# A change to a kernel

A Trainium2 kernel in Tile. Each change is traced through the code before it is run; then its result is given, and at the end why.

## The inputs

From the reference program:

~~~python
D_MODEL = 1024
BATCH = 1
SEQ = 512
DEPTH = 2
N_META = 16
NORM_EPS = 1e-6
CHUNK = 128
CONV_K = 4
N_BRANCH = 4
RWKV_WIDTH = D_MODEL
RWKV_HEAD = 64
RWKV_HEADS = RWKV_WIDTH // RWKV_HEAD
RWKV_W_RANK = 64
RWKV_A_RANK = 64
RWKV_G_RANK = 128
RWKV_V_RANK = 32
RWKV_LN_EPS = 64e-5
SSM_WIDTH = D_MODEL
SSM_HEAD = 64
SSM_HEADS = SSM_WIDTH // SSM_HEAD
SSM_GROUPS = 4
SSM_STATE = 128
RET_HEADS = 8
RET_QK_WIDTH = D_MODEL // 2
RET_V_WIDTH = D_MODEL
RET_QK_HEAD = RET_QK_WIDTH // RET_HEADS
RET_V_HEAD = RET_V_WIDTH // RET_HEADS
ROPE_BASE = 10000.0
LRU_WIDTH = D_MODEL
LRU_BLOCKS = 8
LRU_BLOCK = LRU_WIDTH // LRU_BLOCKS
LRU_C = 8.0
FFN_HIDDEN = -(-8 * D_MODEL // (3 * 256)) * 256
RWKV_SIZES = (RWKV_WIDTH, RWKV_WIDTH, RWKV_WIDTH, RWKV_W_RANK, RWKV_A_RANK, RWKV_G_RANK)
SSM_XBC = SSM_WIDTH + 2 * SSM_GROUPS * SSM_STATE
SSM_SIZES = (SSM_WIDTH, SSM_XBC, SSM_HEADS)
RET_SIZES = (RET_QK_WIDTH, RET_QK_WIDTH, RET_V_WIDTH, RET_V_WIDTH)
~~~

The reference program's inputs, by name, type and shape:

~~~text
x: float32 [1, 512, 1024]
meta: float32 [16, 1024]
norm_mix: float32 [2, 1024]
norm_ffn: float32 [2, 1024]
w_in: float32 [2, 1024, 15632]
rwkv_mu: float32 [2, 3328]
rwkv_w2: float32 [2, 64, 1024]
rwkv_a2: float32 [2, 64, 1024]
rwkv_g2: float32 [2, 128, 1024]
rwkv_vec: float32 [2, 6, 1024]
rwkv_rk: float32 [2, 16, 64]
rwkv_v0: float32 [1, 1024]
rwkv_v1: float32 [1, 1024, 32]
rwkv_v2: float32 [1, 32, 1024]
ssm_conv_w: float32 [2, 4, 2048]
ssm_conv_b: float32 [2, 2048]
ssm_dt_bias: float32 [2, 16]
ssm_a_log: float32 [2, 16]
ssm_d: float32 [2, 16]
ssm_norm: float32 [2, 1024]
lru_conv_w: float32 [2, 4, 1024]
lru_conv_b: float32 [2, 1024]
lru_w_gate: float32 [2, 2, 8, 128, 128]
lru_b_gate: float32 [2, 2, 1024]
lru_lambda: float32 [2, 1024]
w_branch: float32 [2, 4, 1024, 1024]
w_out: float32 [2, 1024, 1024]
w_ffn_in: float32 [2, 1024, 5632]
w_ffn_out: float32 [2, 2816, 1024]
final_norm: float32 [1024]
~~~

## The kernel

This version passes the check below. Parts that the changes do not touch are left out, as marked.

~~~python
import math
from contextlib import ExitStack
import numpy as np
import concourse.bacc as bacc
import concourse.bass as bass
import concourse.tile as tile
from concourse import mybir
from concourse.bass_utils import run_bass_kernel_spmd
F32 = mybir.dt.float32
F32R = mybir.dt.float32r
AF = mybir.ActivationFunctionType
ALU = mybir.AluOpType
PSUM = bass.MemoryType.PSUM
MUL, ADD, SUB, MIN, MAX = ALU.mult, ALU.add, ALU.subtract, ALU.min, ALU.max
DEPTH = 2
D = 1024
NT = 8
T = 528
H2 = 264
META = 16
FH = 2816
NF = FH // 128
C64 = 9
PAD = 48
TP = T + PAD
CL = 88
NC = 6
RWKV0, SSM0, RET0, LRU0, GATE0 = 0, 3328, 6416, 9488, 11536
PCOLS = [
# ... lines 30 to 33 left out
POFF, NPAR = {}, 0
# ... lines 35 to 37 left out
CCOLS = [("ident", 128), ("ones", 128), ("hb", 128), ("cent", 128), ("tri", 128), ("cau", 88),
         ("qdec", 4 * 88), ("kdec", 4 * 88), ("cdec", 4), ("cos", T), ("sin", T)]
COFF, NCST = {}, 0
# ... lines 41 to 43 left out
SOON = 1000
DENSE = 5.4
OTHERS = 8 * (2 * DENSE + 2.6) + DENSE + 4 * (6 * DENSE + 10.4) + 4 * (6 * DENSE + 14.3)
F1, F2, F3 = 48.0, 33.0, 170.0
UV = 2
GK = 2, 3, 3
NCST0 = COFF["qdec"]
def _constants():
    c = np.zeros((128, NCST), np.float32)
    def put(name, a):
        a = np.asarray(a)
        c[: a.shape[0], COFF[name]:COFF[name] + a.shape[1]] = a
# ... lines 56 to 73 left out
    put("cos", np.tile(np.cos(ang), (4, 1)))
    put("sin", np.tile(np.concatenate([-np.sin(ang), np.sin(ang)]), (2, 1)))
    return c
class _Em:
    def __init__(self, ctx, tc, io):
        self.ctx, self.tc, self.nc, self.io = ctx, tc, tc.nc, io
        self.reqs = []
        self.raws, self.nraw = [], 0
        self.wq = None
        self.dq = 0
    def pool(self, name, bufs, space=None, stack=None, side=None):
        kw = {} if space is None else {"space": space}
        if side:
            kw["side"] = side
        return (stack or self.ctx).enter_context(
            self.tc.tile_pool(name=name, bufs=bufs, reuse_waits="tile", **kw))
    def t(self, pool, cols, tag, bufs=None, dt=F32, parts=128):
        shape = [parts] + (list(cols) if isinstance(cols, (list, tuple)) else [cols])
        kw = {} if bufs is None else {"bufs": bufs}
        return pool.tile(shape, dt, tag=tag, name=tag, **kw)
    def soon(self):
        return self.tc.high_priority(offset=SOON)
# ... lines 96 to 111 left out
    def c(self, name, rows=slice(0, 128)):
        w = dict(CCOLS)[name]
        return self.cst[rows, COFF[name]:COFF[name] + w]
    def par(self, name, j=0, n=1, rows=slice(0, 128)):
        o = POFF[name] + j
        return self.pt[rows, o:o + n]
    def load_params(self, l):
        self.pt = self.t(self.cp, NPAR, "par")
        self.nc.sync.dma_start(out=self.pt, in_=self.io["par"][l])
# ... lines 121 to 130 left out
        def ts(out, in_, a, b):
            nc.vector.tensor_scalar(out=out, in0=in_, scalar1=a, scalar2=b, op0=MUL, op1=ADD)
# ... lines 133 to 166 left out
    def load_raw(self):
        raw = self.t(self.wp, [8, 128], "raw", bufs=3)
        self.nc.sync.dma_start(out=raw, in_=self.io["w"][self.nraw])
        self.nraw += 1
        self.raws.append(raw)
    def blocks8(self, reqs):
# ... lines 173 to 176 left out
        self.reqs.extend(reqs + [None] * (8 - len(reqs)))
        hi = self.t(self.wp, [8, 128], "whi", bufs=3, dt=F32R)
        lo = self.t(self.wp, [8, 128], "wlo", bufs=3, dt=F32R)
        n = len(reqs)
        with self.soon():
            nc.scalar.activation(hi[:, :n], raw[:, :n], AF.Copy)
            nc.vector.tensor_tensor(out=lo[:, :n], in0=raw[:, :n], in1=hi[:, :n].bitcast(F32), op=SUB)
        return hi, lo
    def wide(self, n=T):
        ps = self.t(self.psd, [2, 512], "d")
        return ps[:, :, :H2] if n == T else ps[:, 0:1, :n]
    def bank(self, pool):
        return self.t(pool, 512, "s")
    def dense(self, src, c0, X, nk=8, tok=0, n=T, ncol=128):
        nc = self.nc
        name, idx = src
        ps = self.wide(n)
        for k0 in range(0, nk, 8):
            ks = range(k0, min(nk, k0 + 8))
            hi, lo = self.blocks8([(name, idx, k * 128, c0, ncol) for k in ks])
            for k in ks:
                for w, xi in ((hi, 0), (hi, 1), (lo, 0)):
                    xv = v2(X[k][xi][:, tok:tok + n])
                    for h in range(xv.shape[1]):
                        nc.tensor.matmul(ps[:, h], w[:, k - k0], xv[:, h],
                                         start=(k == 0 and w is hi and xi == 0), stop=(k == nk - 1 and w is lo))
        return ps
    def dense_half(self, ws, X, nk, ts):
        ps = self.t(self.psd, [2, 512], "d")[:, 0, :ts.stop - ts.start]
        for k in range(nk):
            hi, lo = ws[k // 8]
            for w, xi in ((hi, 0), (hi, 1), (lo, 0)):
                self.nc.tensor.matmul(ps, w[:, k % 8], X[k][xi][:, ts],
                                      start=(k == 0 and w is hi and xi == 0), stop=(k == nk - 1 and w is lo))
        return ps
    def split(self, x, hpool, htag, ltag, bufs=None, n=T):
        nc = self.nc
        hi = self.t(hpool, T, htag, bufs=bufs, dt=F32R)[:, :n]
        lo = self.t(hpool, T, ltag, bufs=bufs, dt=F32R)[:, :n]
        nc.scalar.activation(hi, x, AF.Copy)
        nc.vector.tensor_tensor(out=lo, in0=x, in1=hi.bitcast(F32), op=SUB)
        return hi, lo
    def halves(self, pool, pairs, use, rows=128):
        n = pairs[0][1].shape[-1]
        w = H2 if n == T else n
        for o in range(0, n, w):
            ps = self.bank(pool)[:rows, :w]
            for i, (lhsT, rhs) in enumerate(pairs):
                self.nc.tensor.matmul(ps, lhsT, rhs[:, o:o + w], start=(i == 0), stop=(i == len(pairs) - 1))
            with self.soon():
                use(ps, slice(o, o + w))
    def norm_begin(self, wname, n):
        self.nw, self.nn, self.nacc = wname, n, None
        self.U = []
    def norm_add(self, j, s, split=True, eng=None):
# ... lines 232 to 234 left out
        if split:
            hi = self.t(self.hp, T, "hh", dt=F32R)[:, :n]
            lo = self.t(self.hp, T, "hl", dt=F32R)[:, :n]
            nc.scalar.activation(hi, s, AF.Copy, scale=self.par(self.nw, j))
            nc.vector.scalar_tensor_tensor(out=lo, in0=s, scalar=self.par(self.nw, j), in1=hi.bitcast(F32),
                                           op0=MUL, op1=SUB)
            self.U.append((hi, lo))
        sq = self.t(self.np, T, "nsq", bufs=3)[:, :n]
        nc.scalar.activation(sq, s, AF.Square)
# ... lines 244 to 246 left out
    def norm_end(self):
        r = self.nr = self.t(self.np, T, "nr")[:, :self.nn]
        with self.soon():
            self.halves(self.psm, [(self.c("ones"), self.nacc)], lambda ps, ts: self.nc.scalar.activation(
                r[:, ts], ps, AF.Ln, bias=self.bias[1e-6], scale=1.0 / D))
            self.nc.scalar.activation(r, r, AF.Exp, scale=-0.5)
    def normed(self, j, s):
        y = self.t(self.np, T, "nhn", bufs=2)[:, :self.nn]
        self.nc.vector.scalar_tensor_tensor(out=y, in0=s, scalar=self.par(self.nw, j), in1=self.nr, op0=MUL, op1=MUL)
        return y
    def conv(self, ps, p, tag, wcol, stride, bcol, j, bufs=None):
        nc = self.nc
        xc = self.t(p, T + 3, tag, bufs=bufs)
        nc.gpsimd.memset(xc[:, T:T + 3], 0.0)
        with self.soon():
            nc.scalar.activation(v2(xc[:, :T]), ps, AF.Identity, bias=self.par(bcol, j),
                                 scale=self.par(wcol, 3 * stride + j))
            for d in (1, 2, 3):
                nc.vector.scalar_tensor_tensor(out=v2(xc[:, d:d + T]), in0=ps,
                                               scalar=self.par(wcol, (3 - d) * stride + j),
                                               in1=v2(xc[:, d:d + T]), op0=MUL, op1=ADD)
        return xc[:, :T]
# ... lines 269 to 274 left out
        ps = self.dense(("w_in", l), LRU0 + j * 128, X)
# ... lines 276 to 308 left out
    def ret_consts(self, p):
        n = NCST - NCST0
        self.rc = self.t(p, n, "rc", bufs=1)
        self.nc.gpsimd.dma_start(out=self.rc, in_=self.io["cst"][:, NCST0:])
    def rcc(self, name, rows=slice(0, 128)):
        o, w = COFF[name] - NCST0, dict(CCOLS)[name]
        return self.rc[rows, o:o + w]
    def rope(self, ps, p, tag, dec, j):
# ... lines 317 to 319 left out
        with self.soon():
            nc.scalar.activation(v2(x), ps, AF.Copy)
        for b in range(4):
            o = (b ^ 1) * 32
# ... lines 324 to 328 left out
        nc.vector.tensor_tensor(
            out=r.rearrange("p (c x) -> p c x", c=NC), in0=x.rearrange("p (c x) -> p c x", c=NC),
            in1=self.rcc(dec)[:, j * CL:(j + 1) * CL].unsqueeze(1).broadcast_to([128, NC, CL]), op=MUL)
        return r
    def transposes(self, src, use):
        nc = self.nc
        k = src.shape[0]
        for a in range(2):
            ps = self.bank(self.psm)[:CL, :3 * k]
            for c in range(3):
                o = (3 * a + c) * CL
                nc.tensor.transpose(ps[:, c * k:c * k + k], src[:, o:o + CL], self.c("ident")[:k, :k])
            with self.soon():
                use(ps, a)
    def ret(self, l, j, X, p, out):
# ... lines 344 to 350 left out
        for e in range(2):
            ps = self.dense(src, RET0 + 1024 + (2 * j + e) * 128, X)
            v = self.t(p, T, "rv", bufs=2)
            with self.soon():
                nc.scalar.activation(v2(v), ps, AF.Copy)
            vs.append(v)
            yield DENSE
# ... lines 358 to 366 left out
        def halfview(t, a):
            return t[:, 3 * a:3 * a + 3].rearrange("p c x -> p (c x)")
        self.transposes(kr, lambda ps, a: nc.scalar.activation(halfview(kT, a), ps, AF.Copy))
        vTs, scs = [], []
        for e in range(2):
            vT = self.t(p, [NC, 128], f"vT{e}", parts=CL)
            self.transposes(vs[e], lambda ps, a: nc.scalar.activation(halfview(vT, a), ps, AF.Copy))
            vTs.append(vT)
            sc = self.t(p, T, f"sc{e}", parts=CL)
            hr = slice(e * 64, e * 64 + 64)
            for a in range(2):
# ... lines 378 to 382 left out
                with self.soon():
                    nc.vector.tensor_tensor(
                        out=sc[:, a * H2:(a + 1) * H2].rearrange("p (c x) -> p c x", c=3),
                        in0=ps.rearrange("p (c x) -> p c x", c=3),
                        in1=self.c("cau", slice(0, CL)).unsqueeze(1).broadcast_to([CL, 3, CL]), op=MUL)
            scs.append(sc)
            yield 2.2
        R = self.t(p, [NC, 128], "R")
# ... lines 391 to 426 left out
    def group(self, fs, after=False):
        for i, f in enumerate(fs):
            ins = f()
            ins = getattr(ins, "ins", ins)
            if i or after:
                self.tc.add_manual_dep(
                    ins, self.glast.name,
                    mybir.DependencyInfo(mybir.DependencyClass.NoSync, mybir.DependencyReason.DATA),
                    reason="accumulation groups of one bank")
            self.glast = ins
    def ssm_common(self, l, X):
        with ExitStack() as st:
            yield from self._ssm_common(l, X, self.pool("dt", 1, stack=st), self.cp)
    def _ssm_common(self, l, X, p, keep):
        nc = self.nc
        ps = self.dense(("w_in", l), SSM0 + 3072, X, ncol=16)
# ... lines 443 to 460 left out
        self.een = self.t(keep, [16, NC], "een", bufs=1)
        nc.gpsimd.dma_start(out=self.een, in_=end.unsqueeze(0).broadcast_to([128, 16, NC]))
        pt = self.bank(self.psm)
        for i, a in enumerate((ac2, dt)):
# ... lines 465 to 478 left out
    def ssm_xbc(self, l, m, X, p, tag):
        nc = self.nc
        ps = self.dense(("w_in", l), SSM0 + 1024 + m * 128, X)
        xc = self.conv(ps, p, tag, "scw", 16, "scb", m)
        th = self.t(p, T, "M", bufs=3)
        nc.scalar.activation(th, xc, AF.Tanh, scale=0.5)
        nc.vector.scalar_tensor_tensor(out=xc, in0=th, scalar=1.0, in1=xc, op0=ADD, op1=MUL)
        return xc
    def ssm(self, l, g, X, p, out):
# ... lines 488 to 506 left out
        for a in range(2):
# ... lines 508 to 511 left out
            with self.soon():
                nc.vector.scalar_tensor_tensor(
                    out=cbm[:, a * H2:(a + 1) * H2].rearrange("p (c x) -> p c x", c=3),
                    in0=ps.rearrange("p (c x) -> p c x", c=3), scalar=0.25,
                    in1=self.c("cau", slice(0, CL)).unsqueeze(1).broadcast_to([CL, 3, CL]), op0=MUL, op1=MUL)
        BT = self.t(p, [NC, 128], "BT", parts=CL)
        self.transposes(Bs, lambda ps, a: nc.scalar.activation(
            BT[:, 3 * a:3 * a + 3].rearrange("p c x -> p (c x)"), ps, AF.Copy, scale=0.5))
        xdt = self.t(p, [NC, 4, 64], "xdt", parts=CL)
        for e in range(2):
            self.transposes(xs[e], lambda ps, a: nc.vector.tensor_tensor(
                out=xdt[:, 3 * a:3 * a + 3, 2 * e:2 * e + 2, :],
                in0=ps.rearrange("p (c h x) -> p c h x", c=3, h=2),
                in1=self.dtT[:, 3 * a:3 * a + 3, 4 * g + 2 * e:4 * g + 2 * e + 2].unsqueeze(3)
                .broadcast_to([CL, 3, 2, 64]), op=MUL))
        yield 4.0
        S = self.t(p, [NC, 256], "S")
        nc.gpsimd.memset(S[:, 0], 0.0)
        for c in range(NC - 1):
            xde = self.t(p, [4, 64], "xde", bufs=2, parts=CL)
            nc.vector.tensor_tensor(out=xde, in0=xdt[:, c], in1=self.dec[:, c, hs].unsqueeze(2)
                                    .broadcast_to([CL, 4, 64]), op=MUL)
            ps = self.bank(self.psm)[:, :256]
            nc.tensor.matmul(ps, BT[:, c], xde.rearrange("p h x -> p (h x)"), start=True, stop=True)
            with self.soon():
                if c == 0:
                    nc.vector.tensor_copy(S[:, 1], ps)
                else:
                    nc.vector.tensor_tensor(out=S[:, c + 1].rearrange("p (h x) -> p h x", h=4),
                                            in0=S[:, c].rearrange("p (h x) -> p h x", h=4),
                                            in1=self.een[:, hs, c:c + 1].broadcast_to([128, 4, 64]), op=MUL)
                    nc.vector.tensor_tensor(out=S[:, c + 1], in0=S[:, c + 1], in1=ps, op=ADD)
        yield 2.5
        ys = []
        for e in range(2):
# ... lines 547 to 549 left out
            for i in range(2):
                acb = self.t(p, T, "acb")
                nc.gpsimd.dma_start(out=acb, in_=self.acd[h0 + i:h0 + i + 1].broadcast_to([128, T]))
                M = self.t(p, T, "M", bufs=3, parts=CL)
                nc.vector.tensor_tensor(
                    out=M.rearrange("p (c x) -> p c x", c=NC), in0=acb[:CL].rearrange("p (c x) -> p c x", c=NC),
                    in1=self.acT[:, :, h0 + i:h0 + i + 1].broadcast_to([CL, NC, CL]), op=SUB)
                nc.scalar.activation(y[i * 64:i * 64 + 64], acb[i * 64:i * 64 + 64], AF.Exp,
                                     bias=self.bias[math.log(0.5)][i * 64:i * 64 + 64])
                nc.vector.tensor_scalar(out=M, in0=M, scalar1=0.0, scalar2=None, op0=MIN)
                nc.scalar.activation(M, M, AF.Exp)
                nc.vector.tensor_tensor(out=M, in0=M, in1=cbm, op=MUL)
                Ms.append(M)
            for a in range(2):
                ts = slice(a * H2, (a + 1) * H2)
                ps = self.bank(self.psm)[:, :H2]
                for c in range(3 * a, 3 * a + 3):
                    nc.tensor.matmul(ps[:, (c - 3 * a) * CL:(c - 3 * a + 1) * CL], S[:, c, e * 128:e * 128 + 128],
                                     Cs[:, c * CL:(c + 1) * CL], start=True, stop=True)
                with self.soon():
                    nc.vector.tensor_tensor(out=y[:, ts], in0=ps, in1=y[:, ts], op=MUL)
                ps = self.bank(self.psm)[:, :H2]
                for i in range(2):
                    for c in range(3 * a, 3 * a + 3):
                        nc.tensor.matmul(ps[i * 64:i * 64 + 64, (c - 3 * a) * CL:(c - 3 * a + 1) * CL],
                                         xdt[:, c, 2 * e + i], Ms[i][:, c * CL:(c + 1) * CL], start=True, stop=True)
                with self.soon():
                    nc.vector.tensor_tensor(out=y[:, ts], in0=ps, in1=y[:, ts], op=ADD)
            nc.vector.scalar_tensor_tensor(out=y, in0=xs[e], scalar=self.der("dskh", 2 * g + e), in1=y,
                                           op0=MUL, op1=ADD)
            nc.vector.tensor_tensor(out=y, in0=y, in1=zs[e], op=MUL)
            ys.append(y)
            yield 3.0
        sqs = []
        for e in range(2):
            sq = self.t(p, T, "M", bufs=3)
            nc.scalar.activation(sq, ys[e], AF.Square)
            sqs.append((self.c("ones"), sq))
        rs = self.t(p, T, "M", bufs=3)
        self.halves(self.psm, sqs, lambda ps, ts: nc.scalar.activation(
            rs[:, ts], ps, AF.Ln, bias=self.bias[1e-5], scale=1.0 / 1024))
        nc.scalar.activation(rs, rs, AF.Exp, bias=self.bias[math.log(0.5)], scale=-0.5)
        for e in range(2):
            nc.vector.scalar_tensor_tensor(out=ys[e], in0=ys[e], scalar=self.par("snorm", 2 * g + e), in1=rs,
                                           op0=MUL, op1=MUL)
            out.append(self.spill("yb", 2 * g + e, ys[e]))
        yield 1.8
    def shift(self, ps, p, tag, muj, pad, bufs=None):
        nc = self.nc
        r = self.r
        if r is not None:
            y = self.t(self.np, T, "nhn", bufs=2)
            with self.soon():
                nc.vector.tensor_tensor(out=v2(y), in0=ps, in1=v2(r), op=MUL)
            ps = v2(y)
        x = self.t(p, pad + T + 1, tag, bufs=bufs)
        if pad:
            nc.gpsimd.memset(x[:, :pad], 0.0)
        nc.gpsimd.memset(x[:, pad + T:], 0.0)
        with self.soon():
            nc.scalar.activation(v2(x[:, pad:pad + T]), ps, AF.Copy, scale=self.der("omu", muj))
            nc.vector.scalar_tensor_tensor(out=v2(x[:, pad + 1:pad + 1 + T]), in0=ps, scalar=self.par("mu", muj),
                                           in1=v2(x[:, pad + 1:pad + 1 + T]), op0=MUL, op1=ADD)
        return x[:, :pad + T]
    def rwkv_common(self, l, S, p):
        nc = self.nc
        src = ("w_in", l)
        self.m576 = self.t(p, TP, "m576", bufs=1)
        nc.gpsimd.memset(self.m576, 1.0)
        nc.gpsimd.memset(self.m576.rearrange("p (c x) -> p c x", c=C64)[:, :, 0:1], 0.0)
        self.X, self.r = self.U, self.nr
        self.wdad = self.shift(self.dense(src, RWKV0 + 3072, self.X), p, "wdad", 24, 0, bufs=1)
        self.sg = self.shift(self.dense(src, RWKV0 + 3200, self.X), p, "sg", 25, 0, bufs=1)
        nc.scalar.activation(self.wdad[:64], self.wdad[:64], AF.Tanh)
        nc.scalar.activation(self.sg, self.sg, AF.Tanh, scale=0.5)
        nc.vector.tensor_scalar(out=self.sg, in0=self.sg, scalar1=0.5, scalar2=0.5, op0=MUL, op1=ADD)
        def normed():
            self.X = [self.split(self.normed(j, S[j]), self.hp, "hh", "hl") for j in range(NT)]
            self.r = None
        self.then = normed
        if l == 0:
            self.vfd = [self.tc.dram_tile([128, T], F32, name=f"vf{j}") for j in range(NT)]
            return
        self.vod = [self.tc.dram_tile([128, T], F32, name=f"vo{j}") for j in range(NT)]
        v1 = self.t(p, TP + 1, "k")[:, :NT * 32].rearrange("p (j x) -> p j x", j=NT)
        nc.gpsimd.dma_start(out=v1, in_=self.io["v1"])
        acc = [self.bank(self.psr)[:32, :H2] for _ in range(2)]
        for j in range(NT):
            if j == UV:
                normed()
            v = self.shift(self.dense(src, RWKV0 + 2048 + j * 128, self.X), p, "v", 16 + j, PAD)
            nc.gpsimd.dma_start(out=self.vod[j], in_=v[:, PAD:])
            for h in range(2):
                nc.tensor.matmul(acc[h], v1[:, j], v[:, PAD + h * H2:PAD + (h + 1) * H2], start=(j == 0),
                                 stop=(j == NT - 1))
        self.t32 = self.t(p, T, "t32", bufs=1, parts=32)
        for h in range(2):
            nc.scalar.activation(self.t32[:, h * H2:(h + 1) * H2], acc[h], AF.Copy)
    def rwkv_front(self, l, j, p, q):
        nc = self.nc
        m = self.psm
        src = ("w_in", l)
        V = slice(PAD, TP)
        sw = self.t(p, [2, 128], "sw")
        nc.gpsimd.dma_start(out=sw, in_=self.io["rsw"][l, j, :, :2])
        g2 = self.t(p, 128, "g2", bufs=2)
        nc.gpsimd.dma_start(out=g2, in_=self.io["rsw"][l, j, :, 2])
        k = self.shift(self.dense(src, RWKV0 + 1024 + j * 128, self.X), p, "k", 8 + j, PAD)
        if self.r is not None:
            self.then()
        lam = self.t(p, TP, "lam")
        nc.gpsimd.memset(lam[:, :PAD], 0.0)
        lv = lam[:, V]
        self.halves(m, [(sw[0:64, 0], self.wdad[0:64])], lambda ps, ts: nc.scalar.activation(
            lv[:, ts], ps, AF.Tanh, bias=self.der("hw0", j), scale=0.5))
        al = 0.5 * math.exp(-0.5)
        nc.vector.tensor_scalar(out=lam[:, V], in0=lam[:, V], scalar1=al, scalar2=al, op0=MUL, op1=ADD)
        ech = self.t(p, TP, "ech")
        nc.vector.tensor_tensor_scan(out=ech, data0=self.m576, data1=lam, initial=0.0, op0=MUL, op1=ADD)
        E = self.t(q, [C64, 65], "E")
        nc.gpsimd.memset(E[:, :, 0:1], 1.0)
        ech3 = ech.rearrange("p (c x) -> p c x", c=C64)
        nc.scalar.activation(E[:, :, 1:], ech3, AF.Exp, scale=-1.0)
        Pc = self.t(q, C64, "Pc", bufs=2)
        nc.gpsimd.tensor_copy(Pc, E[:, :, 64])
        nc.scalar.activation(ech, ech, AF.Exp, bias=self.bias[math.log(0.5)])
        tha = self.t(p, T, "tha")
        self.halves(m, [(sw[64:128, 0], self.wdad[64:128])], lambda ps, ts: nc.scalar.activation(
            tha[:, ts], ps, AF.Tanh, bias=self.der("na0", j), scale=-0.5))
        kk = self.t(p, TP, "kkn")
        nc.scalar.activation(kk, k, AF.Copy, scale=self.par("kk", j))
        tmp = self.t(p, T, "rtmp")
        nc.scalar.activation(tmp, kk[:, V], AF.Square)
        n2 = self.t(p, TP + 1, "r")[:, :T]
        self.halves(m, [(self.c("hb"), tmp)], lambda ps, ts: nc.vector.tensor_scalar(
            out=n2[:, ts], in0=ps, scalar1=1e-24, scalar2=None, op0=MAX))
        nc.scalar.activation(tmp, n2, AF.Ln)
        nc.scalar.activation(tmp, tmp, AF.Exp, scale=-0.5)
        nc.vector.tensor_tensor(out=kk[:, V], in0=kk[:, V], in1=tmp, op=MUL)
        nc.vector.tensor_scalar(out=tmp, in0=tha, scalar1=self.der("kas", j), scalar2=self.der("kab", j),
                                op0=MUL, op1=ADD)
        nc.vector.tensor_tensor(out=k[:, V], in0=k[:, V], in1=tmp, op=MUL)
        b2 = lam
        nc.gpsimd.memset(b2[:, :PAD], 0.0)
        nc.vector.scalar_tensor_tensor(out=b2[:, V], in0=tha, scalar=-1.0, in1=kk[:, V], op0=ADD, op1=MUL)
        AR = self.t(q, [C64, 3, 64], "AR", bufs=2)
        bk = self.t(q, [C64, 3, 64], "bk")
        def c3(x):
            return x.rearrange("p (c x) -> p c x", c=C64)
        lo, hi = slice(0, 64), slice(64, 128)
        for rows, s in ((lo, 0), (hi, 2)):
            nc.vector.tensor_tensor(out=AR[rows, :, s], in0=c3(kk)[rows], in1=E[rows, :, :64], op=MUL)
            nc.vector.tensor_tensor(out=bk[rows, :, s], in0=c3(b2)[rows], in1=ech3[rows], op=MUL)
        nc.vector.tensor_tensor(out=bk[:, :, 1], in0=c3(k), in1=ech3, op=MUL)
        r = self.shift(self.dense(src, RWKV0 + j * 128, self.X), p, "r", j, PAD)
        nc.vector.tensor_tensor(out=AR[:, :, 1], in0=c3(r), in1=E[:, :, 1:], op=MUL)
        nc.vector.scalar_tensor_tensor(out=tmp, in0=r[:, V], scalar=self.par("rk", j), in1=k[:, V], op0=MUL, op1=MUL)
        if l == 0:
            v = self.shift(self.dense(src, RWKV0 + 2048 + j * 128, self.X), p, "v", 16 + j, PAD)
            nc.gpsimd.dma_start(out=self.vfd[j], in_=v[:, V])
        else:
            v = self.t(p, TP + 1, "v")[:, :TP]
            nc.gpsimd.memset(v[:, :PAD], 0.0)
            nc.gpsimd.dma_start(out=v[:, V], in_=self.vod[j])
            vd = self.t(p, TP + 1, "r")[:, :T]
            nc.gpsimd.dma_start(out=vd, in_=self.vfd[j])
            thv = tha
            self.halves(m, [(sw[0:32, 1], self.t32)], lambda ps, ts: nc.scalar.activation(
                thv[:, ts], ps, AF.Tanh, bias=self.der("hv0", j), scale=0.5))
            nc.vector.tensor_tensor(out=vd, in0=vd, in1=v[:, V], op=SUB)
            nc.vector.scalar_tensor_tensor(out=vd, in0=thv, scalar=1.0, in1=vd, op0=ADD, op1=MUL)
            nc.vector.scalar_tensor_tensor(out=v[:, V], in0=vd, scalar=0.5, in1=v[:, V], op0=MUL, op1=ADD)
        bv = self.t(q, T, "bv", bufs=2)
        vv = v[:, V]
        self.halves(m, [(self.c("hb"), tmp)], lambda ps, ts: nc.vector.scalar_tensor_tensor(
            out=bv[:, ts], in0=ps, scalar=0.5, in1=vv[:, ts], op0=MUL, op1=MUL))
        return g2, AR, bk, Pc, v, bv
    def rwkv_inverse(self, l, j, fr, p, q):
        nc = self.nc
        g2, AR, bk, P, v, bv = fr
        lo, hi = slice(0, 64), slice(64, 128)
        Xm = self.t(q, [C64, 64], "Xm")
        MR = self.t(q, [C64, 2, 64], "MR")
        strict = self.c("tri")[:, :64].unsqueeze(1)
        incl = self.c("tri")[:, 64:].unsqueeze(1)
        blocks = [slice(b, b + 32) for b in range(0, 128, 32)]
        for c0 in range(0, C64, 3):
            cs = slice(c0, c0 + 3)
            for own, opp, h in ((lo, hi, 0), (hi, lo, 1)):
                ps = self.bank(self.psr)[:, :384].rearrange("p (c s x) -> p c s x", c=3, s=2)
                for c in range(c0, c0 + 3):
                    nc.tensor.matmul(ps[:, c - c0], bk[own, c, h:h + 2].rearrange("p s x -> p (s x)"),
                                     AR[own, c, h:h + 2], start=True, stop=True)
                b0, b1 = blocks[2 * h:2 * h + 2]
                nc.vector.tensor_tensor(out=Xm[b1, cs, :32], in0=ps[b1, :, h, 32:],
                                        in1=strict[b1, :, 32:].broadcast_to([32, 3, 32]), op=MUL)
                nc.vector.tensor_tensor(out=Xm[b0, cs], in0=ps[b0, :, h], in1=strict[b0].broadcast_to([32, 3, 64]),
                                        op=MUL)
                nc.vector.tensor_tensor(out=MR[:, cs, h], in0=ps[:, :, 1 - h], in1=incl.broadcast_to([128, 3, 64]),
                                        op=MUL)
                nc.vector.tensor_tensor(out=AR[opp, cs, 2 * h], in0=ps[opp, :, h],
                                        in1=strict[opp].broadcast_to([64, 3, 64]), op=MUL)
        BK = self.t(q, [C64, 2, 64], "BK")
        for c0, n in ((0, 5), (5, 4)):
            for rows, h in ((lo, 0), (hi, 1)):
                ps = self.bank(self.psr).rearrange("p (c x) -> p c x", c=8)
                for c in range(c0, c0 + n):
                    nc.tensor.transpose(ps[:, c - c0], bk[rows, c, h:h + 2].rearrange("p s x -> p (s x)"),
                                        self.c("ident", rows)[:, rows])
                nc.scalar.activation(BK[:, c0:c0 + n, h], ps[:, :n], AF.Copy)
        SU = self.t(q, [C64, 2, 64], "SU")
        nc.gpsimd.memset(SU[lo, 0, 0], 0.0)
        nc.gpsimd.memset(SU[hi, 0, 1], 0.0)
        for c0 in range(0, C64, 8):
            n = min(8, C64 - c0)
            ps = self.bank(self.psr).rearrange("p (c x) -> p c x", c=8)
            for c in range(c0, c0 + n):
                for rows, opp in ((lo, hi), (hi, lo)):
                    nc.tensor.matmul(ps[opp, c - c0], v[rows, c * 64:c * 64 + 64], self.c("cent", rows)[:, rows],
                                     start=True, stop=True)
            nc.scalar.activation(SU[hi, c0:c0 + n, 0], ps[hi, :n], AF.Copy)
            nc.scalar.activation(SU[lo, c0:c0 + n, 1], ps[lo, :n], AF.Copy)
        i = self.ninv
        self.ninv += 1
        xd = self.tc.dram_tile([C64, 128, 32], F32, name=f"xd{i}")
        nd = self.tc.dram_tile([C64, 128, 32], F32, name=f"nd{i}")
        nc.gpsimd.dma_start(out=xd.rearrange("c r t -> r c t"), in_=Xm[:, :, :32])
        nl = 4 * C64
        Xl = self.t(q, 1056, "Xl", parts=nl)
        Nl = self.t(q, 2 * TP, "NS", parts=nl)
        nc.gpsimd.dma_start(out=Xl[:, :1024], in_=xd.rearrange("c (g i) t -> (c g) (i t)", g=4))
        nc.gpsimd.memset(Nl[:, :1024], 0.0)
        nc.gpsimd.memset(Nl[:, :1024:33], 1.0)
        X3, N3 = (x[:, :1024].rearrange("p (i t) -> p i t", i=32) for x in (Xl, Nl))
        for a in range(31, 0, -1):
            w = 32 - a
            pr = self.t(q, 288, "sm", bufs=2, parts=nl)[:, :a * w].rearrange("p (i t) -> p i t", i=a)
            nc.vector.tensor_tensor(out=pr, in0=X3[:, :a, a:a + 1].broadcast_to([nl, a, w]),
                                    in1=N3[:, a:a + 1, a:].broadcast_to([nl, a, w]), op=MUL)
            nc.vector.tensor_tensor(out=N3[:, :a, a:], in0=N3[:, :a, a:], in1=pr, op=ADD)
        nc.gpsimd.dma_start(out=nd.rearrange("c (g i) t -> (c g) (i t)", g=4), in_=Nl[:, :1024])
        NS = self.t(q, 2 * TP, "NS").rearrange("p (a c x) -> p a c x", a=2, c=C64)
        for h in range(2):
            b0, b1 = blocks[2 * h:2 * h + 2]
            nc.gpsimd.memset(NS[b1, 0, :, :32], 0.0)
            nc.gpsimd.dma_start(out=NS[b0, 0, :, :32], in_=nd[:, b0].rearrange("c r t -> r c t"))
            nc.gpsimd.dma_start(out=NS[b1, 0, :, 32:], in_=nd[:, b1].rearrange("c r t -> r c t"))
        return Xm, MR, BK, SU, NS
    def rwkv_back(self, l, j, fr, iv, p, q):
        nc = self.nc
        g2, AR, bk, P, v, bv = fr
        Xm, MR, BK, SU, NS = iv
        lo, hi = slice(0, 64), slice(64, 128)
        blocks = [slice(b, b + 32) for b in range(0, 128, 32)]
        N, S = NS[:, 0], NS[:, 1]
        NTr, G1 = (self.t(q, [C64, 32], "sm", bufs=2) for _ in range(2))
        nc.vector.transpose(NTr, N[:, :, :32])
        def bank():
            return self.bank(self.psr)[:, :C64 * 32].rearrange("p (c x) -> p c x", c=C64)
        ps = bank()
        for h in range(2):
            b0, b1 = blocks[2 * h:2 * h + 2]
            for c in range(C64):
                nc.tensor.matmul(ps[b1, c], Xm[b0, c, 32:], NTr[b0, c], start=True, stop=True)
            nc.scalar.activation(G1[b1], ps[b1], AF.Copy)
        ps = bank()
        for h in range(2):
            b0, b1 = blocks[2 * h:2 * h + 2]
            for c in range(C64):
                nc.tensor.matmul(ps[b0, c], G1[b1, c], N[b1, c, 32:], start=True, stop=True)
            nc.scalar.activation(N[b0, :, 32:], ps[b0], AF.Copy)
        nc.gpsimd.memset(S[:, 0], 0.0)
        halves = ((lo, 0, 0), (hi, 1, 2))
        for c in range(C64):
            ps = self.bank(self.psr)[:, :64]
            self.group([lambda rows=rows, h=h, s=s: nc.tensor.matmul(ps[rows], AR[:, c, s], SU[:, c, h], start=True, stop=True)
                        for rows, h, s in halves[::-1]])
            G = self.t(q, 64, "G", bufs=2)
            nc.vector.tensor_copy(G, ps)
            ps = self.bank(self.psr)[:, :64]
            for rows, h, s in halves:
                nc.tensor.matmul(ps[rows], N[rows, c], G[rows], start=True, stop=True)
            nc.vector.tensor_copy(SU[lo, c, 0], ps[lo])
            nc.vector.tensor_copy(SU[hi, c, 1], ps[hi])
            if c == C64 - 1:
                break
            Pc = P[:, c:c + 1]
            if c:
                PS_ = self.t(q, 64, "PS_", bufs=2)
                nc.gpsimd.tensor_scalar(out=PS_, in0=S[:, c], scalar1=Pc, scalar2=None, op0=MUL)
            ps = self.bank(self.psr)[:, :64]
            self.group([lambda rows=rows, h=h, s=s: nc.tensor.matmul(ps[rows], BK[:, c, h], SU[:, c, h], start=True, stop=True)
                        for rows, h, s in halves[::-1]])
            for rows, h in ((lo, 0), (hi, 1)):
                if c:
                    nc.vector.scalar_tensor_tensor(out=SU[rows, c + 1, h], in0=ps[rows], scalar=Pc[rows],
                                                   in1=PS_[rows], op0=MUL, op1=ADD)
                else:
                    nc.vector.tensor_scalar(out=SU[rows, c + 1, h], in0=ps[rows], scalar1=Pc[rows], scalar2=None,
                                            op0=MUL)
                nc.gpsimd.tensor_copy(S[rows, c + 1], SU[rows, c + 1, h])
        y = self.t(p, T, "wy")
        y2 = self.t(p, T, "wy2")
        for c0, c1 in ((0, 8), (8, 9)):
            ps = self.bank(self.psr)
            for rows, h, s in halves:
                for c in range(c0, c1):
                    o = ps[rows, (c - c0) * 64:(c - c0) * 64 + 64]
                    fs = [lambda: nc.tensor.matmul(o, SU[:, c, h], MR[:, c, h], start=(c == 0), stop=True)]
                    if c:
                        fs.insert(0, lambda: nc.tensor.matmul(o, S[rows, c], AR[rows, c, 1], start=True, stop=False))
                    self.group(fs, after=c > c0)
            a = max(c0 * 64, PAD)
            src = ps[:, a - c0 * 64:(c1 - c0) * 64]
            nc.vector.tensor_copy(y[:, a - PAD:c1 * 64 - PAD], src)
            nc.scalar.activation(y2[:, a - PAD:c1 * 64 - PAD], src, AF.Square)
        return y, y2, bv, g2
    def rwkv_finish(self, j, back):
        nc = self.nc
        y, y2, bv, g2 = back
        self.halves(self.psr, [(self.c("hb"), y2)], lambda ps, ts: nc.scalar.activation(
            y2[:, ts], ps, AF.Ln, bias=self.bias[64e-5], scale=1.0 / 64))
        nc.scalar.activation(y2, y2, AF.Exp, scale=-0.5)
        nc.vector.tensor_tensor(out=y, in0=y, in1=y2, op=MUL)
        nc.vector.scalar_tensor_tensor(out=y, in0=y, scalar=self.par("lnw", j), in1=bv, op0=MUL, op1=ADD)
        self.halves(self.psr, [(g2, self.sg)], lambda ps, ts: nc.vector.scalar_tensor_tensor(
            out=y[:, ts], in0=y[:, ts], scalar=self.par("lnb", j), in1=ps, op0=ADD, op1=MUL))
        return y
    def spill(self, name, j, y):
        d = self.tc.dram_tile([128, y.shape[-1]], F32, name=f"{name}{self.l}_{j}")
        self.nc.gpsimd.dma_start(out=d, in_=y)
        return d
    def gate(self, l, b, m, X, tp, tok, n):
        nc = self.nc
        pg = self.dense(("w_in", l), GATE0 + b * D + m * 128, X, tok=tok, n=n)
        th = self.t(tp, T, "gth")[:, :n]
        with self.soon():
            nc.scalar.activation(v2(th), pg, AF.Tanh, scale=0.5)
            return self.spill(f"g{b}", m, th)
    def branch(self, l, b, Yd, Gd, X, M, tp, yp, tok, n):
        nc = self.nc
        Y = []
        for d in Yd:
            y = self.t(yp, T, "yraw", bufs=3)[:, :n]
            nc.gpsimd.dma_start(out=y, in_=d[:, tok:])
            Y.append(self.split(y, yp, "yh", "yl", n=n))
        for m in range(NT):
            th = self.t(tp, T, "gth")[:, :n]
            if Gd[m] is not None:
                nc.gpsimd.dma_start(out=th, in_=Gd[m])
            else:
                pg = self.dense(("w_in", l), GATE0 + b * D + m * 128, X, tok=tok, n=n)
                nc.scalar.activation(v2(th), pg, AF.Tanh, scale=0.5)
            pz = self.dense(("w_branch", (l, b)), m * 128, Y, n=n)
            if M[m] is None:
                M[m] = self.t(self.ap, T, "acc")[:, :n]
                nc.vector.scalar_tensor_tensor(out=v2(M[m]), in0=v2(th), scalar=1.0, in1=pz, op0=ADD, op1=MUL)
            else:
                nc.vector.scalar_tensor_tensor(out=v2(th), in0=v2(th), scalar=1.0, in1=pz, op0=ADD, op1=MUL)
                nc.vector.tensor_tensor(out=M[m], in0=M[m], in1=th, op=ADD)
            yield
    def others(self, l, X, G, tg, tok, n, YB, YC, YD):
        gates = iter([(b, m) for b in (3, 2, 0, 1) for m in range(NT)])
        def gate(k):
            for _ in range(k):
                b, m = next(gates, (None, None))
                if b is not None:
                    G[b][m] = self.gate(l, b, m, X, tg, tok, n)
                    yield DENSE
        def pool(name):
            self.st2.close()
            self.st2 = ExitStack()
            self.p2 = self.pool(name, 1, stack=self.st2)
        self.st2 = ExitStack()
        pool("lru")
        for j in range(8):
            yield from self.lru(l, j, X, self.p2, YD)
            yield from gate(GK[0])
        self.st2.close()
        yield from self.ssm_common(l, X)
        pool("ret")
        self.ret_consts(self.p2)
        for j in range(4):
            yield from self.ret(l, j, X, self.p2, YC)
            yield from gate(GK[1])
        pool("ssm")
        for g in range(4):
            yield from self.ssm(l, g, X, self.p2, YB)
            yield from gate(GK[2])
    def layer(self, l, S, sst, sd):
        nc = self.nc
        self.l = l
        last = l == DEPTH - 1
        tok = META if last else 0
        n = T - tok
        YA, YB, YC, YD = [], [], [], []
        G = [[None] * NT for _ in range(4)]
        with ExitStack() as st:
            p = self.pool("rwkvp", 1, stack=st, side="right")
            q = self.pool("rwkvq", 1, stack=st, side="right")
            self.rwkv_common(l, S, p)
            fr = self.rwkv_front(l, 0, p, q)
            X = self.X
            sst.close()
            gst = ExitStack()
            tg = self.pool("gates", 1, stack=gst)
            work = self.others(l, X, G, tg, tok, n, YB, YC, YD)
            left, slots = OTHERS + DENSE * min(32, 8 * GK[0] + 4 * GK[1] + 4 * GK[2]), [w for _ in range(NT) for w in (F1, F2)]
            slots[-1] = F3
            def fill():
                nonlocal left
                goal = left * (1 - slots[0] / sum(slots)) if slots else -1e9
                del slots[:1]
                while left > goal:
                    c = next(work, None)
                    if c is None:
                        break
                    left -= c
            for j in range(NT):
                iv = self.rwkv_inverse(l, j, fr, p, q)
                fill()
                bk = self.rwkv_back(l, j, fr, iv, p, q)
                YA.append(self.spill("ya", j, self.rwkv_finish(j, bk)))
                if j + 1 < NT:
                    fr = self.rwkv_front(l, j + 1, p, q)
                fill()
        fill()
        self.st2.close()
        gst.close()
        M = [None] * NT
        yst = ExitStack()
        yp = self.pool("y", 8, stack=yst, side="right")
        tp = self.pool("gate", 3, stack=yst, side="right")
        self.ap = self.pool("acc", 8, stack=yst, side="right")
        for b, y in ((3, YD), (2, YC)):
            for _ in self.branch(l, b, y, G[b], X, M, tp, yp, tok, n):
                pass
        for b, y in ((0, YA), (1, YB)):
            for _ in self.branch(l, b, y, G[b], X, M, tp, yp, tok, n):
                pass
        MX = [self.split(M[m], self.hp, "hh", "hl", n=n) for m in range(NT)]
        yst.close()
        S2 = []
        sst = self.stream()
        with ExitStack() as st:
            p = self.pool("res", 3, stack=st)
            self.norm_begin("nffn", n)
            for m in range(NT):
                s = self.t(p, T, "sold")[:, :n]
                nc.gpsimd.dma_start(out=s, in_=sd[m][:, tok:])
                ps = self.dense(("w_out", l), m * 128, MX, n=n)
                o = self.t(self.sp, T, "acc")[:, :n]
                with self.soon():
                    nc.vector.scalar_tensor_tensor(out=v2(o), in0=ps, scalar=0.5, in1=v2(s), op0=MUL, op1=ADD)
                S2.append(o)
                self.norm_add(m, o)
            self.norm_end()
        with ExitStack() as st:
            p = self.pool("ffn", 22, stack=st)
            X, r = self.U, self.nr
            Fx = []
            for f in range(NF):
                pg = self.dense(("w_ffn_in", l), f * 128, X, n=n)
                g = self.t(p, T, "fg", bufs=2)[:, :n]
                th = self.t(p, T, "fth", bufs=2)[:, :n]
                nc.vector.tensor_tensor(out=v2(g), in0=pg, in1=v2(r), op=MUL)
                nc.scalar.activation(th, g, AF.Tanh, scale=0.5)
                nc.vector.scalar_tensor_tensor(out=th, in0=th, scalar=1.0, in1=g, op0=ADD, op1=MUL)
                nc.gpsimd.tensor_tensor(out=th, in0=th, in1=r, op=MUL)
                pu = self.dense(("w_ffn_in", l), FH + f * 128, X, n=n)
                nc.vector.tensor_tensor(out=v2(th), in0=pu, in1=v2(th), op=MUL)
                Fx.append(self.split(th, p, "fh", "fl", n=n))
            if last:
                self.norm_begin("fnorm", n)
            else:
                self.load_params(l + 1)
                self.derive_params()
                self.norm_begin("nmix", n)
            for m in range(NT):
                if last and m == NT - 1:
                    self.finish(l, Fx, S2, n)
                    break
                ps = self.dense(("w_ffn_out", l), m * 128, Fx, nk=NF, n=n)
                with self.soon():
                    nc.vector.scalar_tensor_tensor(out=v2(S2[m]), in0=ps, scalar=0.5, in1=v2(S2[m]),
                                                   op0=MUL, op1=ADD)
                self.norm_add(m, S2[m], split=not last)
                if not last:
                    nc.gpsimd.dma_start(out=self.sd1[m], in_=S2[m])
            if not last:
                self.norm_end()
        return S2, sst
    def finish(self, l, Fx, S2, n):
        nc = self.nc
        j, w = NT - 1, n // 2
        ws = [self.blocks8([("w_ffn_out", l, k * 128, j * 128, 128) for k in range(k0, min(NF, k0 + 8))])
              for k0 in range(0, NF, 8)]
        tss = [slice(h * w, (h + 1) * w) for h in range(2)]
        pss = [self.dense_half(ws, Fx, NF, ts) for ts in tss]
        pool = (0, 2, 4)
        for i in pool:
            nc.gpsimd.tensor_scalar(out=S2[i], in0=S2[i], scalar1=self.par(self.nw, i), scalar2=None, op0=MUL)
        for ts, ps in zip(tss, pss):
# ... lines 1053 to 1070 left out
    def stream(self):
        sst = ExitStack()
        self.sp = self.pool("s", 8, stack=sst)
        self.np = self.pool("norm", 1, stack=sst)
        return sst
    def trunk(self):
# ... lines 1077 to 1079 left out
        S = []
# ... lines 1081 to 1099 left out
def v2(ap):
    return ap.rearrange("p (h t) -> p h t", h=2 if ap.shape[-1] == T else 1)
NBLK = DEPTH * (122 * 8 + 8 + 256 + 64 + 44 * 8 + 24 * 8)
def _params(a):
    par = np.zeros((DEPTH, 128, NPAR), np.float32)
    def put(l, name, v):
        v = v.reshape(-1, 128).T
        par[l, :, POFF[name]:POFF[name] + v.shape[1]] = v
# ... lines 1108 to 1128 left out
def _pack(a, reqs):
    w = np.zeros((NBLK // 8, 128, 8, 128), np.float32)
    for i, r in enumerate(reqs):
        if r is not None:
            name, idx, k0, c0, n = r
            w[i // 8, :, i % 8, :n] = a[name][idx][k0:k0 + 128, c0:c0 + n]
    return w
def kernel(**inputs):
# ... lines 1137 to 1152 left out
    io = {k: nc.dram_tensor(k, v.shape, F32, kind="ExternalInput").ap() for k, v in arrays.items()}
    io["w"] = nc.dram_tensor("w", (NBLK // 8, 128, 8, 128), F32, kind="ExternalInput").ap()
    io["out"] = nc.dram_tensor("out", (NT, 128, T - META), F32, kind="ExternalOutput").ap()
# ... lines 1156 to 1165 left out
~~~

## The check

Each version is built for the chip and then run in the instruction-level simulator with its race detector on. The run must end, and the outputs must be finite and agree with the reference within bounds. A version can fail by a data race, a semaphore race, a deadlock, NaN or inf, wrong values, a read of memory that it has not written, or a refusal by the build. The simulator fills memory that was never written with NaN and refuses most reads of bytes that still belong to an earlier tile. Tile gives a tile its slot at its first write; tiles of one tag take their slots in the order in which the code first writes them, while other ready work may be reordered; a deadlock over slots is found when the kernel is built.

## Change 1, to the kernel above

~~~diff
--- before.py
+++ after.py
@@ -749,6 +749,8 @@
                                         op=MUL)
                 nc.vector.tensor_tensor(out=AR[opp, cs, 2 * h], in0=ps[opp, :, h],
                                         in1=strict[opp].broadcast_to([64, 3, 64]), op=MUL)
+        nc.gpsimd.tensor_tensor(out=bk.rearrange("p c s x -> p c (s x)"), in0=bk.rearrange("p c s x -> p c (s x)"),
+                                in1=P.unsqueeze(2).broadcast_to([128, C64, 192]), op=MUL)
         BK = self.t(q, [C64, 2, 64], "BK")
         for c0, n in ((0, 5), (5, 4)):
             for rows, h in ((lo, 0), (hi, 1)):
@@ -811,13 +813,13 @@
             b0, b1 = blocks[2 * h:2 * h + 2]
             for c in range(C64):
                 nc.tensor.matmul(ps[b1, c], Xm[b0, c, 32:], NTr[b0, c], start=True, stop=True)
-            nc.scalar.activation(G1[b1], ps[b1], AF.Copy)
+            nc.vector.tensor_copy(G1[b1], ps[b1])
         ps = bank()
         for h in range(2):
             b0, b1 = blocks[2 * h:2 * h + 2]
             for c in range(C64):
                 nc.tensor.matmul(ps[b0, c], G1[b1, c], N[b1, c, 32:], start=True, stop=True)
-            nc.scalar.activation(N[b0, :, 32:], ps[b0], AF.Copy)
+            nc.vector.tensor_copy(N[b0, :, 32:], ps[b0])
         nc.gpsimd.memset(S[:, 0], 0.0)
         halves = ((lo, 0, 0), (hi, 1, 2))
         for c in range(C64):
@@ -833,20 +835,15 @@
             nc.vector.tensor_copy(SU[hi, c, 1], ps[hi])
             if c == C64 - 1:
                 break
-            Pc = P[:, c:c + 1]
-            if c:
-                PS_ = self.t(q, 64, "PS_", bufs=2)
-                nc.gpsimd.tensor_scalar(out=PS_, in0=S[:, c], scalar1=Pc, scalar2=None, op0=MUL)
             ps = self.bank(self.psr)[:, :64]
             self.group([lambda rows=rows, h=h, s=s: nc.tensor.matmul(ps[rows], BK[:, c, h], SU[:, c, h], start=True, stop=True)
                         for rows, h, s in halves[::-1]])
             for rows, h in ((lo, 0), (hi, 1)):
                 if c:
-                    nc.vector.scalar_tensor_tensor(out=SU[rows, c + 1, h], in0=ps[rows], scalar=Pc[rows],
-                                                   in1=PS_[rows], op0=MUL, op1=ADD)
+                    nc.vector.scalar_tensor_tensor(out=SU[rows, c + 1, h], in0=S[rows, c], scalar=P[rows, c:c + 1],
+                                                   in1=ps[rows], op0=MUL, op1=ADD)
                 else:
-                    nc.vector.tensor_scalar(out=SU[rows, c + 1, h], in0=ps[rows], scalar1=Pc[rows], scalar2=None,
-                                            op0=MUL)
+                    nc.vector.tensor_copy(SU[rows, c + 1, h], ps[rows])
                 nc.gpsimd.tensor_copy(S[rows, c + 1], SU[rows, c + 1, h])
         y = self.t(p, T, "wy")
         y2 = self.t(p, T, "wy2")
~~~

### Trace

1. The diff, in order.
 - Hunk 1 (`rwkv_inverse`, after the `c0` loop over Xm/MR/AR): a new `nc.gpsimd.tensor_tensor` multiplies all of `bk` (pool q, `[128, C64, 3, 64]`, viewed `[128, 9, 192]`) in place by `P.unsqueeze(2)`, broadcast to 192.
 - Hunk 2 (`rwkv_back`): two PSUM evacuations, into `G1[b1]` and `N[b0, :, 32:]`, move from ScalarE to VectorE.
 - Hunk 3 (`rwkv_back`): the tag `PS_` and its GpSimd multiply go away. The state update becomes `S[rows, c] * P[rows, c:c + 1] + ps[rows]`, and for c = 0 a plain `tensor_copy`.

2. Algebra of hunks 1 and 3. Before, `SU[rows, c + 1, h]` = ps·Pc + S·Pc, with ps = BKᵀ·SU. `BK[:, c, h]` is the transpose of `bk[rows, c, h:h+2]`, so its 64 columns are the key channels on partitions `rows`, and these become the output partitions of the matmul. Scaling `bk[rows, c]` by `P[rows, c]` therefore scales output row by row with the same factor. For c = 0, S[:, 0] is zero, so ps alone is right. For c = 4, S·P + scaled ps equals the old value up to rounding. At c = 8 the loop breaks before the update; BK[:, 8] is scaled but never used there. The values agree.

3. Do other readers of `bk` need it unscaled? The matmuls `bk[own, c, h:h + 2]` against `AR[own, c, h:h + 2]` stand before the new line for all c0 = 0, 3, 6. The write after those reads is a dependency that Tile tracks from the access history. After the new line only the transposes read `bk`; `rwkv_back` unpacks it but does not use it. In the next `rwkv_front` a new `bk` tile is taken. Closed.

4. Legality of the new operands. `bk` is SBUF and `P` is `Pc` in pool q, also SBUF, so GpSimd touches no PSUM. Shapes: `(s x)` = 3·64 = 192, P is `[128, 9]` → `[128, 9, 1]` → `[128, 9, 192]`. In-place equal addresses with equal patterns read each element before it is written. `P` is written by `nc.gpsimd.tensor_copy(Pc, E[:, :, 64])`, full 128 partitions by 9; both run on Pool with the same partitions per core. The Trainium skill's page on the GPSIMD engine warns about reading partitions that another core wrote; here core k reads only its own 16. Closed.

5. Who wrote every byte of `bk` that the new line reads? The writers are in `rwkv_front`:
 `for rows, s in ((lo, 0), (hi, 2)):` ... `nc.vector.tensor_tensor(out=bk[rows, :, s], ...)`, and
 `nc.vector.tensor_tensor(out=bk[:, :, 1], in0=c3(k), in1=ech3, op=MUL)`.
 By hand:
 - s = 0: partitions 0–63 written, all 9 chunks.
 - s = 1: partitions 0–127 written.
 - s = 2: partitions 64–127 written.
 Left unwritten: `bk[64:128, :, 0]` and `bk[0:64, :, 2]`, each 9·64 = 576 fp32 elements per partition. No `memset` on `bk` appears in `rwkv_front` or `rwkv_inverse`, and both functions are printed whole.

6. Does some line fill those two holes under another name? `AR` has the same layout and the same holes, and there `AR[opp, cs, 2 * h]` fills them: hi with slot 0, lo with slot 2. The loop holds no such write for `bk`. `b2` is an alias of `lam`, not of `bk`. Nothing fills them.

7. Did the old readers avoid the holes? Matmul, h = 0: `bk[lo, c, 0:2]`; h = 1: `bk[hi, c, 1:3]`. The transposes take the same `rows, h` pairs: lo with slots 0–1, hi with slots 1–2. All of that is written. The new line is the first reader of hi slot 0 and lo slot 2, because it takes all 128 partitions and all 192 columns.

8. Could the holes hold harmless data? At l = 0, j = 0 the tile is fresh: either never-written bytes, filled with NaN, or bytes of some earlier tile. At j = 1 the single slot of tag `bk` is reused and the holes were written only by the previous tile's in-place multiply, so they belong to that earlier tile. At l = 1 pool q opens again on the right side, where layer 0 put `y`, `gate` and `acc`. In each case the read is of bytes that this tile never wrote, which the check does not allow.

9. Would NaN reach an output instead? The multiplied holes go back into the same holes, and by step 7 no later line reads those. So NaN would stay inside `bk`; the fault is the read itself, not a poisoned result.

10. Hunk 2. `G1[b1]` and `ps[b1]` share partitions, fp32, one PSUM input. VectorE reads quadrant b1 of h = 0 while TensorE may go on to h = 1 in another quadrant of that bank; the PSUM page of the Trainium skill measured different quadrants of one bank as clean, and Tile orders same-bank pairs of engines besides. `N[b0, :, 32:]` gets the same values as before. Closed.

11. Hunk 3, operands. `in0=S[rows, c]` and the pointer scalar `P[rows, c:c + 1]` start in the same quadrant, and `ps[rows]` is the only PSUM input. S[rows, c] for c ≥ 1 comes from `nc.gpsimd.tensor_copy(S[rows, c + 1], SU[rows, c + 1, h])` of the previous trip; Tile puts the wait between Pool and VectorE. The removed `PS_` has no other reader, and its slots only free space.

12. Weighing. Arithmetic, engine moves and ordering hold. The new full-tile multiply reads `bk[64:128, :, 0]` and `bk[0:64, :, 2]`, which no line writes, on the first inverse call and on every schedule. The forecast is a refused read of unwritten memory, at l = 0, j = 0 or at the latest on the reused slot at j = 1.

Verdict before the run: it reads memory that it has not written, or goes out of bounds (chance of passing: 4 in 100).

### Result

The version read memory that it had not written, or went out of bounds.

~~~text
RuntimeError: Attempt to read data for sbuf tensor bk_509 (id: 99) accessed memory that's partially uninitialized
~~~

## Trying a fix

Step 5 of the trace found this fault. The message's partially uninitialized tensor `bk_509` is the tile `bk`, whose `bk[64:128, :, 0]` and `bk[0:64, :, 2]` the added full-tile GpSimd multiply reads. The repair should scale only the written slots, which are the ones the transposes use.

~~~diff
--- before.py
+++ after.py
@@ -750,6 +750,7 @@
                 nc.vector.tensor_tensor(out=AR[opp, cs, 2 * h], in0=ps[opp, :, h],
                                         in1=strict[opp].broadcast_to([64, 3, 64]), op=MUL)
-        nc.gpsimd.tensor_tensor(out=bk.rearrange("p c s x -> p c (s x)"), in0=bk.rearrange("p c s x -> p c (s x)"),
-                                in1=P.unsqueeze(2).broadcast_to([128, C64, 192]), op=MUL)
+        for rows, h in ((lo, 0), (hi, 1)):
+            bs = bk[rows, :, h:h + 2].rearrange("p c s x -> p c (s x)")
+            nc.gpsimd.tensor_tensor(out=bs, in0=bs, in1=P[rows].unsqueeze(2).broadcast_to([64, C64, 128]), op=MUL)
         BK = self.t(q, [C64, 2, 64], "BK")
         for c0, n in ((0, 5), (5, 4)):
~~~

The two multiplies cover slots 0 and 1 on partitions 0 to 63 and slots 1 and 2 on 64 to 127: all written, each scaled once, and exactly what the transposes read. No tile is added. The upper multiply starts at partition 64 and reads `P`, which Pool wrote from partition 0; the passing kernel already had such a shift, in `S[rows, c + 1]` before `S[:, c]`. A fault hidden in the later hunks is the remaining risk, and looks small. Chance of passing: 91 in 100.

The patched version passed the check.

The pass confirms the cause: once each half scales only its written slots, the unwritten read is gone, and no second fault shows. The patch cures the fault and gives up only the single full-tile instruction: two GpSimd multiplies do the work, and the rest of the change stays. No run tested hunks 2 and 3 alone, and the patched version was not run on a chip. Another place to mend is `rwkv_front`, where a `memset` could write the two holes before the full-tile multiply reads them; that was not run.

## Why change 1 failed

The deciding rule comes from the check's text: an operand of a multiply such as this GpSimd `tensor_tensor` may not read memory that the version has not written, whether or not the result is used. Before the change, the operands `bk[own, c, h:h + 2]` and `bk[rows, c, h:h + 2]` protected these lines, since they follow the written halves.

On a chip (not run) the code shows the stray products go back into the holes, which no later line reads, so the results would not change: only the checker objects. The repair's upper half starts at partition 64, so its Q7 cores differ from those that wrote `P` from partition 0. The simulator pass does not settle on the chip whether that pair is ordered.

The trace in hindsight. The forecast was right. Step 5 decided it by listing the writers of `bk`, and steps 6 and 7 closed the ways out. The count of 576 elements per partition holds. The two runs settle that the full-tile read is refused and that the patched version, which reads only written slots, passes. The message does not say at which call the read was refused; the first call, as step 12 has it, remains likely. Step 9's claim that NaN would stay inside `bk` follows from the readers in step 7 and was not run.

To carry over. When a change replaces per-half operands by one operation on a whole tile, list which partitions and slots the tile's writers cover and compare them with the new operand, even if the extra results are never used.
